# A change to a kernel

A Trainium2 kernel in Tile. Each change is traced through the code before it is run; then its result is given, and at the end why.

## The inputs

From the reference program:

~~~python
D_MODEL = 1024
BATCH = 1
SEQ = 256
DEPTH = 2
CHUNK = 128
N_SGU_GROUPS = 8
SGU_WIDTH = D_MODEL
SGU_GROUP = SGU_WIDTH // N_SGU_GROUPS
DIFF_HEAD_DIM = 64
N_DIFF_HEADS = D_MODEL // (2 * DIFF_HEAD_DIM)
DIFF_QK_WIDTH = N_DIFF_HEADS * 2 * DIFF_HEAD_DIM
DIFF_V_WIDTH = N_DIFF_HEADS * 2 * DIFF_HEAD_DIM
Q_BLOCK = 128
ROPE_THETA = 10000.0
N_BRANCH = 2
IN_WIDTH = 2 * SGU_WIDTH + 2 * DIFF_QK_WIDTH + DIFF_V_WIDTH + N_BRANCH * D_MODEL
SPLITS = [SGU_WIDTH, 2 * SGU_WIDTH, 2 * SGU_WIDTH + DIFF_QK_WIDTH,
          2 * SGU_WIDTH + 2 * DIFF_QK_WIDTH,
          2 * SGU_WIDTH + 2 * DIFF_QK_WIDTH + DIFF_V_WIDTH]
D_FF = 2816
ALPHA = (2.0 * DEPTH) ** 0.25
BETA = (8.0 * DEPTH) ** -0.25
LN_EPS = 1e-5
kernel_name = "hybrid_sgu_diffattn_macaron_deepnorm"
_drawn_inputs = setup_inputs
def setup_inputs(seed: int = 0) -> dict:
    key = jax.random.key(seed)
    ks = jax.random.split(key, 20)
    f32 = jnp.float32
    nrm = lambda k, shape, s: jax.random.normal(k, shape, f32) * s
    x = jax.random.normal(ks[0], (BATCH, SEQ, D_MODEL), f32)
    w_in = nrm(ks[1], (DEPTH, D_MODEL, IN_WIDTH), D_MODEL ** -0.5)
    gate_b = nrm(ks[2], (DEPTH, N_BRANCH, D_MODEL), 0.02)
    sgu_ln_g = 1.0 + nrm(ks[3], (DEPTH, SGU_WIDTH), 0.02)
    sgu_ln_b = nrm(ks[4], (DEPTH, SGU_WIDTH), 0.02)
    sgu_w = nrm(ks[5], (DEPTH, N_SGU_GROUPS, CHUNK, CHUNK), CHUNK ** -0.5)
    sgu_b = 1.0 + nrm(ks[6], (DEPTH, N_SGU_GROUPS, CHUNK), 0.02)
    lam = nrm(ks[7], (DEPTH, 4, DIFF_HEAD_DIM), 0.1)
    diff_ln_g = 1.0 + nrm(ks[8], (DEPTH, 2 * DIFF_HEAD_DIM), 0.02)
    w_branch = jnp.concatenate([
        nrm(ks[9], (DEPTH, 1, SGU_WIDTH, D_MODEL), BETA * SGU_WIDTH ** -0.5),
        nrm(ks[10], (DEPTH, 1, DIFF_V_WIDTH, D_MODEL), BETA * DIFF_V_WIDTH ** -0.5)], axis=1)
    w_out = nrm(ks[11], (DEPTH, D_MODEL, D_MODEL), BETA * D_MODEL ** -0.5)
    ffn_w1 = nrm(ks[12], (DEPTH, 2, D_MODEL, D_FF), D_MODEL ** -0.5)
    ffn_w3 = nrm(ks[13], (DEPTH, 2, D_MODEL, D_FF), D_MODEL ** -0.5)
    ffn_w2 = nrm(ks[14], (DEPTH, 2, D_FF, D_MODEL), BETA * D_FF ** -0.5)
    ln_g = 1.0 + nrm(ks[15], (DEPTH, 3, D_MODEL), 0.02)
    ln_b = nrm(ks[16], (DEPTH, 3, D_MODEL), 0.02)
    return {"x": x, "w_in": w_in, "gate_b": gate_b, "sgu_ln_g": sgu_ln_g,
            "sgu_ln_b": sgu_ln_b, "sgu_w": sgu_w, "sgu_b": sgu_b, "lam": lam,
            "diff_ln_g": diff_ln_g, "w_branch": w_branch, "w_out": w_out,
            "ffn_w1": ffn_w1, "ffn_w3": ffn_w3, "ffn_w2": ffn_w2,
            "ln_g": ln_g, "ln_b": ln_b}
def setup_inputs(seed=0):
    import zlib
    import numpy as np
    out = dict(_drawn_inputs(seed))
    spreads = {}
    factors = {'gate_b': 8.0,
     'sgu_ln_g': 161.768,
     'sgu_ln_b': 161.522,
     'sgu_b': 96.049,
     'lam': 3.78,
     'diff_ln_g': 33.259}
    for name, (base, spread) in spreads.items():
        noise = np.random.default_rng([zlib.crc32(name.encode()), seed]).standard_normal(out[name].shape)
        drawn = base * np.exp(spread * noise) if base else spread * noise
        out[name] = __import__('jax').numpy.asarray(drawn.astype(out[name].dtype))
    for name, factor in factors.items():
        out[name] = (out[name] * factor).astype(out[name].dtype)
    return out
~~~

## The kernel

This version passes the check below. Parts that the changes do not touch are left out, as marked.

~~~python
import math
from contextlib import ExitStack, contextmanager, nullcontext
import numpy as np
import concourse.bass as bass
import concourse.tile as tile
from concourse import mybir
from concourse._compat import with_exitstack
from concourse.masks import make_causal_mask, make_identity
F32 = mybir.dt.float32
F32R = mybir.dt.float32r
BF16 = mybir.dt.bfloat16
I32 = mybir.dt.int32
U16 = mybir.dt.uint16
AF = mybir.ActivationFunctionType
ALU = mybir.AluOpType
AX = mybir.AxisListType
P = 128
D = 1024
T = 256
NT = T // P
KT = D // P
DEPTH = 2
DFF = 2816
FT = DFF // P
NB = 5
FB = 4 * NB
FA = FB - 4
HEADS = 8
HD = 64
GROUPS = 8
ALPHA = (2.0 * DEPTH) ** 0.25
EPS = 1e-5
CH = 2048
HC = CH // 2
NEG = -1e30
TAIL = 8
ROPE_THETA = 10000.0
STEP = 1000
WARM = 37
BIG = 3e38
RAW, HL = 4, 8
RSQRT_START = -554050368.0
def lambda_init(layer):
    return 0.8 - 0.6 * math.exp(-0.3 * layer)
@with_exitstack
def trunk(ctx, tc, x, xT, w13a, w13b, w2, wb, wqk, wu, wg, wgr, wbr, wbrr, wo, gateb, gatebr, sgug, sgub, sguwT, sgubias, lam, diffg,
          lng, lnb, lngT, lnbT, cosT, sinT, out):
    nc = tc.nc
    V, A, G, PE = nc.vector, nc.scalar, nc.gpsimd, nc.tensor
    ctx.enter_context(tc.manual_schedule(engines={mybir.EngineType.PE}))
    const = ctx.enter_context(tc.tile_pool(name="const", bufs=1))
    raw_pool = ctx.enter_context(tc.tile_pool(name="raw", bufs=RAW))
    hi_pool = ctx.enter_context(tc.tile_pool(name="hi", bufs=HL))
    lo_pool = ctx.enter_context(tc.tile_pool(name="lo", bufs=HL))
    xs = ctx.enter_context(tc.tile_pool(name="xs", bufs=2))
    act = ctx.enter_context(tc.tile_pool(name="act", bufs=26))
    res = ctx.enter_context(tc.tile_pool(name="res", bufs=2))
    tmp = ctx.enter_context(tc.tile_pool(name="tmp", bufs=2))
    small = ctx.enter_context(tc.tile_pool(name="small", bufs=3))
    psum = ctx.enter_context(tc.tile_pool(name="psum", bufs=4, space=bass.MemoryType.PSUM))
    serial = [0]
    def name(s):
        serial[0] += 1
        return f"{s}_{serial[0]}"
    def bank():
        return psum.tile([P, 512], F32, tag="main", name=name("bank"))
    def side_bank():
        return psum.tile([P, 512], F32, tag="side", name=name("sbank"))
    def slots(s, n, dtype=F32):
        return [act.tile([P, 512], dtype, tag="slot", name=name(s)) for _ in range((n + 1) // 2)]
    def view(tiles, per=2):
        return lambda k: tiles[k // per][:, (k % per) * T : (k % per + 1) * T]
    def both(k):
        return x_cat[k // 4][:, k % 4]
    def parts(f):
        return (lambda k: f(k)[:, :T]), (lambda k: f(k)[:, T:])
    def t512(s, n=3):
        return tmp.tile([P, 512], F32, tag="main", name=name(s), bufs=n)
    def s512(s, n=4):
        return tmp.tile([P, 512], F32, tag="side", name=name(s), bufs=n)
    def sm(s, n, dtype=F32, bufs=2):
        return small.tile([P, n], dtype, tag=f"{s}{n}", name=name(s), bufs=bufs)
    chunk = [0]
    def step():
        chunk[0] += 1
        tc.cur_priority = chunk[0] * STEP
    tc.cur_priority = 0
    @contextmanager
    def soon():
        was = tc.cur_priority
        tc.cur_priority = max(0, was - 2 * STEP)
        yield
        tc.cur_priority = was
    clock = [0.0]
    tasks = []
    def beat(w):
        clock[0] += w
        for task in list(tasks):
            if task[0] <= clock[0]:
                turn(task)
    def turn(task):
        try:
            task[0] = clock[0] + next(task[1])
        except StopIteration:
            tasks.remove(task)
    def beside(task, delay):
        tasks.append([clock[0] + delay, task])
    def finish_tasks():
        while tasks:
            for task in list(tasks):
                turn(task)
    gate, behind_norm = [], [None]
    latest, added, emptied, silu, turned_by, loaded, spread = [None, None], [None], [None], [None], [None], [None], [None]
    def behind(ins):
        return tc.issue_after(ins) if ins is not None else nullcontext()
    def stream(src, width=CH, sub=HC, lent=(), after=(None, None)):
        step()
        raw = raw_pool.tile([P, CH], F32, tag="raw", name=name("raw"))
# ... lines 119 to 125 left out
        for o in range(0, width, HC):
            if o // HC in lent:
                hi, lo = ([act.tile([P, 512], F32R, tag="slot", name=name(n)) for _ in range(2)] for n in ("lhi", "llo"))
                at = [(hi[j], lo[j]) for j in range(2)]
            else:
                hi = hi_pool.tile([P, HC], F32R, tag="hi", name=name("whi"))
                lo = lo_pool.tile([P, HC], F32R, tag="lo", name=name("wlo"))
# ... lines 133 to 140 left out
        return out
    def planes(v):
        return v.bitcast(U16).rearrange("p (w c) -> p w c", w=2)
    def numbers(v):
        return v.bitcast(U16).rearrange("p (c w) -> p w c", w=2)
    def parted(src, out):
        for w in range(2):
            G.tensor_copy(out=planes(out)[:, w], in_=numbers(src)[:, w])
    def moved(src, out):
        return nc.sync.dma_start(out.bitcast(U16).rearrange("p (k t) -> p k t", t=P), src.bitcast(U16),
                                 transpose=True).ins
    def joined(src, out, eng):
        for w in range(2):
            eng.tensor_copy(out=numbers(out)[:, w], in_=planes(src)[:, w])
    def transposed(src, out, via, lead, first, second, eng):
        if lead:
            yield lead
        with behind(behind_norm[0] if lead else None):
            parted(src, out)
        yield first
        with behind(loaded[0]):
            moved(out, via)
        yield second
        joined(via, out, eng)
    def split(hi, lo, src):
        a = A.activation(hi, src, AF.Copy)
        return a.ins, V.tensor_tensor(out=lo, in0=src, in1=hi.bitcast(F32), op=ALU.subtract).ins
    def rsqrt(v, eps, mid=None):
        ve, y = sm("ve", 1), sm("yi", 1, I32)
        V.tensor_scalar(out=ve, in0=v, scalar1=eps, scalar2=None, op0=ALU.add)
        V.tensor_scalar(out=y, in0=ve.bitcast(I32), scalar1=-0.5, scalar2=RSQRT_START, op0=ALU.mult, op1=ALU.add)
        y = y.bitcast(F32)
        for e in (-26 / 27, -8 / 9, -2 / 3):
            a, z = sm("nwa", 1), sm("nwy", 1)
            V.tensor_scalar(out=a, in0=y, scalar1=y, scalar2=ve, op0=ALU.mult, op1=ALU.mult)
            last = V.tensor_scalar(out=z, in0=a, scalar1=3.0 * 2.0 ** e, scalar2=y, op0=ALU.subtract, op1=ALU.mult)
            if mid is not None:
                mid.append(last.ins)
            y = z
        return y
    def rsqrt4(v, scale):
        ve, y = sm("ve", 4), sm("yi", 4, I32)
        G.tensor_scalar(out=ve, in0=v, scalar1=scale, scalar2=None, op0=ALU.mult)
        G.tensor_scalar(out=y, in0=ve.bitcast(I32), scalar1=-0.5, scalar2=RSQRT_START, op0=ALU.mult, op1=ALU.add)
# ... lines 185 to 192 left out
        return y
    def three(ps, xh, xl, w_hi, w_lo, start, stop):
        for n, (w, xx) in enumerate([(w_hi, xh), (w_lo, xh), (w_hi, xl)]):
            PE.matmul(ps, xx, w, start=start and n == 0, stop=stop and n == 2)
    def gemm_a2(srcs, xc, zs, rs=lambda: s512("r"), scale=1.0):
        b, got = [], []
        for src in srcs:
            got += stream(src)
            for hi, _ in got[-2:]:
                b.append(bank())
                for k in range(KT):
                    PE.matmul(b[-1], hi[:, k * P : (k + 1) * P], xc(k), start=k == 0, stop=False)
                beat(0.65)
        for n, (_, lo) in enumerate(got):
            s = slice(n % 2 * T, (n % 2 + 1) * T)
            if n % 2 == 0:
                r, z = rs(), zs(n // 2)
            for k in range(KT):
                PE.matmul(b[n][:, :T], lo[:, k * P : (k + 1) * P], xc(k)[:, :T], start=False, stop=k == KT - 1)
            emptied[0] = A.activation(r[:, s], b[n][:, T:], AF.Copy, scale=scale).ins
            if scale == 1.0:
                a = V.tensor_tensor(out=z[:, s], in0=b[n][:, :T], in1=r[:, s], op=ALU.add)
            else:
                a = V.scalar_tensor_tensor(out=z[:, s], in0=b[n][:, :T], scalar=scale, in1=r[:, s], op0=ALU.mult,
                                           op1=ALU.add)
            added[0] = a.ins
            beat(0.35)
            if n % 2:
                yield n // 2, z
    def rows_b(ps, t, k0, piece, xh, xl, kts, c0=0, n=512, first=0):
        hi, lo = piece
        for j in range(2):
            k, o = k0 + j, j * 512 + c0
            wh, wl = (w[j][:, c0 : c0 + n] if isinstance(w, list) else w[:, o : o + n] for w in (hi, lo))
            three(ps[:, :n], xh(k)[:, t * P : (t + 1) * P], xl(k)[:, t * P : (t + 1) * P], wh, wl,
                  k == first, k == (first - 1) % kts)
        beat(n / 1024)
    def gemm_b(src, kts, xh, xl, done, tail=4, last=()):
        blocks = [[(bank(), c, n) for c, n in (last if t else ()) or ((0, 512),)] for t in range(NT)]
        held = []
        for c in range(0, kts, 4):
            nk = min(4, kts - c)
            for i, piece in enumerate(stream(src[:, c * 512 : (c + nk) * 512], nk * 512)):
                k = c + 2 * i
                if k >= kts - tail:
                    held.append((k, piece))
                    continue
                for t in range(NT):
                    for ps, o, n in blocks[t]:
                        rows_b(ps, t, k, piece, xh, xl, kts, o, n)
        for t in range(NT):
            for ps, o, n in blocks[t]:
                for k, piece in held:
                    rows_b(ps, t, k, piece, xh, xl, kts, o, n)
                done(t, ps[:, :n], o, n)
    def gemm_b2(srcs, xh, xl, done, norm=None, second=(0, 1)):
        lent, after = [()] * 4, [(None, None)] * 4
        if norm:
            lent = [(0, 1), (0,), (), ()]
            after[1:3] = (None, norm.ends[0]), (norm.ends[0], norm.ends[0])
        ps = [[bank() for _ in range(2)] for _ in range(NT)]
        got = [[None] * 4 for _ in range(2)]
        for t in range(NT):
            order = second if t else (0, 1)
            for c in order:
                if norm:
                    norm.ready(t, c)
                    after[3] = [norm.ends[1]] * 2
                for m in range(2):
                    n = 2 * c + m
                    if t == 0:
                        got[m][2 * c : 2 * c + 2] = stream(srcs[m][:, c * CH : (c + 1) * CH], sub=512, lent=lent[n],
                                                           after=after[n])
                    for i in range(2 * c, 2 * c + 2):
                        rows_b(ps[t][m], t, 2 * i, got[m][i], xh, xl, KT, first=order[0] * KT // 2)
            with behind(latest[0] if t == 0 else None):
                done(t, ps[t])
    def gemm_first(srcs, done):
        step()
        ps = [[bank() for _ in range(2)] for _ in range(NT)]
        raw = [[raw_pool.tile([P, CH], F32, tag="raw", name=name("raw")) for _ in range(2)] for _ in range(2)]
        for k0, nk in ((0, 1), (1, 1), (2, 1), (3, 1), (4, 2), (6, 2)):
            xr = slots("xraw", 2)[0][:, : nk * T]
            nc.sync.dma_start(xr, xT[:, k0 * T : (k0 + nk) * T])
            c, k = k0 // 4, k0 % 4
            if nk == 2 or k % 2 == 0:
                w = [[p.tile([P, HC], F32R, tag=n, name=name("w" + n)) for p, n in ((hi_pool, "hi"), (lo_pool, "lo"))]
                     for _ in range(2)]
            for m in range(2):
                (A if k0 + m == 0 else nc.sync).dma_start(raw[c][m][:, k * 512 : (k + nk) * 512],
                                                          srcs[m][:, k0 * 512 : (k0 + nk) * 512])
            x = x_cat[c][:, k : k + nk]
            split(x[:, :, :T], x[:, :, T:], xr.rearrange("p (k t) -> p k t", k=nk))
            ws = [[[v[:, (k + j) % 2 * 512 : (k + j) % 2 * 512 + 512] for v in w[m]] for m in range(2)]
                  for j in range(nk)]
            for j in range(nk):
                for m in range(2):
                    split(*ws[j][m], raw[c][m][:, (k + j) * 512 : (k + j + 1) * 512])
            end = k0 + nk == KT
            for ts in ((0,), (1,)) if end else ((0, 1),):
                for j in range(nk):
                    for m in range(2):
                        hi, lo = ws[j][m]
                        for y, o in ((hi, 0), (hi, T), (lo, 0)):
                            for t in ts:
                                PE.matmul(ps[t][m], x[:, j, o + t * P : o + (t + 1) * P], y,
                                          start=k0 + j == 0 and o == 0 and y is hi,
                                          stop=k0 + j == KT - 1 and y is lo)
                        beat(0.25 * len(ts))
                if end:
                    done(ts[0], ps[ts[0]])
    warm = const.tile([P, P], BF16, name="warm")
    V.memset(warm, 0.0)
    A.activation(sm("first", 1), warm[:, :1], AF.Silu)
    b = side_bank()
    for _ in range(WARM):
        PE.matmul(b[:, :P], warm, warm, start=True, stop=True)
    x_cat = [xs.tile([P, 4, 512], F32R, tag="x", name=name("x")) for _ in range(2)]
    ident = const.tile([P, P], F32, name="ident")
    make_identity(nc, ident)
    mask = const.tile([P, T], F32, name="mask")
    cos_t = const.tile([P, T], F32, name="cos_t")
    sin_t = const.tile([P, T], F32, name="sin_t")
    dgs = const.tile([P, DEPTH], F32, name="dgs")
    gbh = const.tile([P, DEPTH, 2, KT], F32, name="gbh")
    ln_g, ln_b = (const.tile([P, DEPTH, 3, KT], F32, name=n) for n in ("ln_g", "ln_b"))
    neg_lam = []
    x_tok = [res.tile([P, D], F32, tag="y", name=name("xtok")) for _ in range(NT)]
    def setup(after):
# ... lines 322 to 324 left out
        for dst, src in ((x_tok[0], x[:P, :]), (x_tok[1], x[P:, :]), (cos_t, cosT), (sin_t, sinT), (dgs, diffg),
# ... lines 326 to 329 left out
            V.tensor_copy(first[:, :1], after)
            G.dma_start(dst, src)
        yield 12
        with behind(added[0]):
            V.tensor_scalar(out=gbh, in0=gbh, scalar1=0.5, scalar2=None, op0=ALU.mult)
        pr = s512("lampr").rearrange("p (l f d) -> p l f d", l=DEPTH, f=4)[:, :, :2]
        for j in range(2):
            with behind(added[0]):
                V.tensor_tensor(out=pr[:, :, j], in0=lam_t[:, :, 2 * j], in1=lam_t[:, :, 2 * j + 1], op=ALU.mult)
        ls = const.tile([P, DEPTH, 2], F32, name="ls")
        V.tensor_reduce(out=ls, in_=pr, op=ALU.add, axis=AX.X)
        A.activation(ls, ls, AF.Exp)
        for l in range(DEPTH):
            nl = const.tile([P, 1], F32, name=f"neg_lam{l}")
            V.tensor_scalar(out=nl, in0=ls[:, l, 1:2], scalar1=ls[:, l, 0:1], scalar2=-lambda_init(l),
                            op0=ALU.subtract, op1=ALU.add)
            neg_lam.append(nl)
            with behind(added[0]):
                V.tensor_scalar(out=dgs[:, l : l + 1], in0=dgs[:, l : l + 1], scalar1=1.0 - lambda_init(l),
                                scalar2=None, op0=ALU.mult)
    def bc_load(src, after):
        t = res.tile([P, D], F32, tag="bc", name=name("bc"), bufs=2)
        V.tensor_copy(t[:, :1], after)
        spread[0] = G.dma_start(t, src.partition_broadcast(P)).ins
        return t
    class Norm:
        def __init__(self, l, i, scale, eps, after, last=False):
            self.scale, self.eps, self.last, self.done = scale, eps, last, set()
            self.ends, self.xhi, self.xlo, self.mid = [None] * NT, {}, {}, []
            self.gT, self.bT = (v[:, l, i] for v in (ln_g, ln_b))
            self.y = x_tok
            self.group = 256 if last else 512
            self.st = [sm("st", D // self.group * 6, bufs=2) for _ in range(NT)]
            self.g, self.b = bc_load(lng[l, i], after), bc_load(lnb[l, i], after)
            if last:
                A.activation(self.g, self.g, AF.Copy, scale=-0.5)
                self.minus = s512("minus")
                A.activation(self.minus[:, :P], ident, AF.Copy, scale=-1.0)
                self.eps_t = self.minus[:, 2 * P : 2 * P + 1]
                V.memset(self.eps_t, eps)
                with behind(silu[0]):
                    A.activation(sm("first", 1), mask[:, :1], AF.Sqrt)
            else:
                self.via = []
                self.x = [xs.tile([P, 4, 512], F32R, tag="x", name=name("x")) for _ in range(2)]
        def part(self, t, c, ps):
            s = slice(c, c + ps.shape[1])
            with behind(self.xlo.get((0, 0))):
                V.scalar_tensor_tensor(out=self.y[t][:, s], in0=self.y[t][:, s], scalar=self.scale, in1=ps,
                                       op0=ALU.mult, op1=ALU.add)
            for o in range(s.start, s.stop, self.group):
                g = o // self.group * 6
                V.bn_stats(out=self.st[t][:, g : g + 6], in_=self.y[t][:, o : o + self.group])
            if self.last and t == NT - 1 and s.stop < D:
                V.tensor_tensor(out=self.y[t][:, s], in0=self.y[t][:, s], in1=self.g[:, s], op=ALU.mult)
        def finish(self, t, waits):
            y = self.y[t]
            mv = sm("mv", 2)
            V.bn_aggr(out=mv, in_=self.st[t])
            if not self.last:
                r = rsqrt(mv[:, 1:2], self.eps, self.mid if t else None)
                for s in (slice(512, D), slice(0, 512)):
                    self.ends[t] = V.tensor_scalar(out=y[:, s], in0=y[:, s], scalar1=mv[:, 0:1], scalar2=r,
                                                   op0=ALU.subtract, op1=ALU.mult).ins
                beside(self.turned(t, waits), 0)
                self.via.append(s512("nvia"))
                if t == 0:
                    parted(y[:, 512:], self.via[t])
                else:
                    for n in range(NT):
                        beside(self.sent(n), (1.2, 3.2)[n])
                return
            cuts = [slice(*c) for c in ((768, D), (512, 768), (0, 512))]
            ve, sd, r, a = (sm(n, 1) for n in ("ve", "nwy", "nwa", "nwy"))
            G.tensor_scalar(out=ve, in0=mv[:, 1:2], scalar1=self.eps, scalar2=None, op0=ALU.add)
            A.activation(sd, mv[:, 1:2], AF.Sqrt, bias=self.eps_t)
            rows = [y[:, s] for s in cuts]
            if t == NT - 1:
                rows[1:] = [side_bank()[:, : s.stop - s.start] for s in cuts[1:]]
                for b, s in zip(rows[1:], cuts[1:]):
                    PE.matmul(b, ident, y[:, s], start=True, stop=False)
                diag = self.minus[:, P : 2 * P]
                A.activation(diag, self.minus[:, :P], AF.Copy, scale=mv[:, 0:1])
                for b, s in zip(rows[1:], cuts[1:]):
                    PE.matmul(b, diag, self.g[:, s], start=False, stop=True)
            for s in cuts[: 1 if t == NT - 1 else 3]:
                V.scalar_tensor_tensor(out=y[:, s], in0=y[:, s], scalar=mv[:, 0:1], in1=self.g[:, s],
                                       op0=ALU.subtract, op1=ALU.mult)
            V.reciprocal(out=r, in_=sd)
            V.tensor_scalar(out=a, in0=r, scalar1=r, scalar2=ve, op0=ALU.mult, op1=ALU.mult)
            V.tensor_scalar(out=r, in0=a, scalar1=3.0, scalar2=r, op0=ALU.subtract, op1=ALU.mult)
            for n, (s, v) in enumerate(zip(cuts, rows)):
                V.scalar_tensor_tensor(out=y[:, s], in0=v, scalar=r, in1=self.b[:, s], op0=ALU.mult, op1=ALU.add)
                (nc.sync, A)[n % 2].dma_start(out[t * P : (t + 1) * P, s], y[:, s])
        def turned(self, t, wait):
            yield wait
            self.done.add((t, 0))
            b = side_bank()
            for k in range(4):
                PE.transpose(b[:, k * P : (k + 1) * P], self.y[t][:, k * P : (k + 1) * P], ident)
            self.affine(t, 0, b, s512("xf"), 4)
            yield (9, 8.2)[t]
            with behind(self.xlo[1, 1]):
                for v, op in ((self.g, ALU.mult), (self.b, ALU.add)):
                    V.tensor_tensor(out=self.y[t], in0=self.y[t], in1=v, op=op)
        def sent(self, t):
            p, v = self.via[t], s512("ntwo")
            with behind(loaded[0]):
                gate.append([3, moved(p, v)])
            yield (0.2, 1.7)[t]
            self.done.add((t, 1))
            with soon():
                A.activation(numbers(p)[:, 0], planes(v)[:, 0], AF.Copy)
                behind_norm[0] = G.tensor_copy(out=numbers(p)[:, 1], in_=planes(v)[:, 1]).ins
            self.affine(t, 1, p, p, 2)
            if t == 0:
                with soon():
                    p, y = self.via[1], self.y[1][:, 512:]
                    A.activation(planes(p)[:, 0], numbers(y)[:, 0], AF.Copy)
                    G.tensor_copy(out=planes(p)[:, 1], in_=numbers(y)[:, 1])
        def affine(self, t, h, src, xf, n):
            with soon():
                for k in range(0, 4, n):
                    for j in range(k, k + n):
                        s, f = slice(j * P, (j + 1) * P), slice(h * 4 + j, h * 4 + j + 1)
                        A.activation(xf[:, s], src[:, s], AF.Identity, scale=self.gT[:, f], bias=self.bT[:, f])
                    hi, lo = (self.x[h][:, k : k + n, o + t * P : o + (t + 1) * P] for o in (0, T))
                    with behind(self.mid[1] if (t, h) == (0, 1) else None):
                        last = split(hi, lo, xf[:, k * P : (k + n) * P].rearrange("p (k t) -> p k t", k=n))
            self.xhi[t, h], self.xlo[t, h] = last
            if (t, h) == (1, 1):
                latest[:] = last
        def ready(self, t, h):
            assert (t, h) in self.done, (t, h)
        def close(self):
            nonlocal x_cat
            if not self.last:
                x_cat = self.x
            return self
    def ffn(l, f, i, norm, last=False):
        xh, xl = parts(both)
        h_hi = [act.tile([P, 512], F32R, tag="slot", name=name("hhi")) for _ in range(FT // 2)]
        h_lo = [act.tile([P, 512], F32R, tag="slot", name=name("hlo")) for _ in range(FT // 2)]
        hh, hl = view(h_hi), view(h_lo)
        def front(n, wait):
            def done(t, ps):
                pool, tag = ((act, "val"), (res, "bc"))[n % 2]
                p = pool.tile([P, D], F32, tag=tag, name=name("planes"), bufs=2).rearrange("p (w c) -> p w c", w=2)
                s = p[:, 1]
                with behind(norm.xhi[1, 0] if norm and (n, t) == (0, 0) else None):
                    silu[0] = A.activation(s, ps[0], AF.Silu).ins
                added[0] = V.tensor_tensor(out=s, in0=s, in1=ps[1], op=ALU.mult).ins
                beside(turned(n, t, s, p, wait[t]), 0)
                if norm is None and (n, t) == (1, 0):
                    beside(setup(s[:, :1]), 0)
            return done
        def turned(n, t, s, p, wait):
            lead = 3.5 if n == 0 and norm else 0
            yield from transposed(s, p[:, 0], p[:, 1], lead, wait - lead, 0.6, G)
            x = p[:, 0].rearrange("p (k t) -> p k t", k=4)
            yield 0.6
            for j in range(2):
                k = (n * 4 if n < NB - 1 else FT - 4) // 2 + j
                hi, lo = (v[k].rearrange("p (k t) -> p k t", k=2)[:, :, t * P : (t + 1) * P] for v in (h_hi, h_lo))
                f = x[:, 2 * j : 2 * j + 2]
                with behind(silu[0]):
                    A.activation(hi, f, AF.Copy)
                with behind(added[0]):
                    V.tensor_tensor(out=lo, in0=f, in1=hi.bitcast(F32), op=ALU.subtract)
        for n in range(NB):
            srcs = [w13b[l, f, m * NB + n] for m in range(2)]
            if n == 0 and norm is None:
                gemm_first(srcs, front(n, (10.3, 10.3)))
            else:
                gemm_b2(srcs, xh, xl, front(n, (13.3, 10.3)), norm=norm if n == 0 else None)
        for j in range(FA, FT - 4, 2):
            for m, z in gemm_a2([w13a[l, f, j - FA + m] for m in range(2)], both, lambda m: t512("silu")):
                s = z[:, :T]
                silu[0] = A.activation(s, s, AF.Silu).ins
                V.tensor_tensor(out=s, in0=s, in1=z[:, T:], op=ALU.mult)
                split(hh(j + m), hl(j + m), s)
        ln = Norm(l, i, 2.0 * ALPHA, 4.0 * EPS, s[:, :1], last)
        gemm_b(w2[l, f, 0], FT, hh, hl, lambda t, p, c, n: ln.part(t, 0, p))
        def done(t, p, c, n):
            ln.part(t, 512 + c, p)
            if c + n == 512:
                ln.finish(t, (2, 2.2)[t])
        gemm_b(w2[l, f, 1], FT, hh, hl, done, tail=14, last=((0, 256), (256, 256)) if last else ())
        return ln.close()
    def mixer(l, i, norm):
        xh, xl = parts(both)
        V_, VAL_ = 0, 1
        val = [act.tile([P, 2, 512], F32, tag="val", name=name("val"), bufs=2) for _ in range(NT)]
        def got_val(t, ps):
            for h in range(2):
                A.activation(val[t][:, h], ps[h], AF.Copy)
        gemm_b2([wb[l, VAL_, 0], wb[l, VAL_, 1]], xh, xl, got_val, norm=norm)
        hb = slots("hb", 2 * KT, F32R)
        def rope(src, scale):
            (_, z), = gemm_a2([src], both, lambda m: slots("z", 2)[0], lambda: t512("r"), scale)
            sw, r = t512("swap"), slots("qk", 2)[0]
            for h in range(2):
                nc.sync.dma_start(sw[h::2, :], z[1 - h :: 2, :])
            r3, z3, s3 = (v.rearrange("p (j t) -> p j t", j=2) for v in (r, z, sw))
            c, s = (v.unsqueeze(1).to_broadcast([P, 2, T]) for v in (cos_t, sin_t))
            V.tensor_tensor(out=r3, in0=z3, in1=c, op=ALU.mult)
            turned_by[0] = G.tensor_tensor(out=s3, in0=s3, in1=s, op=ALU.mult).ins
            def rest():
                with behind(added[0]):
                    V.tensor_tensor(out=r, in0=r, in1=sw, op=ALU.add)
                yield 0
            beside(rest(), 1.55)
            return r
        def attend(hp, qT, kT):
# ... lines 544 to 546 left out
            def rows(z, m, j, o, n):
                return z[m * HD : (m + 1) * HD, j * T + o : j * T + o + n]
            def scores(t):
                nk = (t + 1) * P
                banks = [side_bank() for _ in range(2)]
                for j in range(2):
                    for m in range(2):
                        PE.matmul(banks[m][:, j * nk : (j + 1) * nk], rows(qT, m, j, t * P, P), rows(kT, m, j, 0, nk),
                                  start=True, stop=True)
                return banks
            def exps(t, banks):
                nk = (t + 1) * P
                pp = []
                for m in range(2):
                    o = m * 4 + t * 2
                    p = s512("pp", 4)[:, : 2 * nk]
                    for j in range(2):
                        s, a = slice(j * nk, (j + 1) * nk), slice(o + j, o + j + 1)
                        V.tensor_tensor_reduce(out=p[:, s], in0=banks[m][:, s], in1=mask[:, T - nk :], scale=-1.0,
                                               scalar=BIG, op0=ALU.add, op1=ALU.min, accum_out=mx[:, a])
                        A.activation(p[:, s], p[:, s], AF.Exp, bias=mx[:, a], scale=-1.0, accum_out=sums[:, a])
                    pp.append(p)
                return pp
            def less(t, pp, out):
                nk = (t + 1) * P
                for j in range(2):
                    s = slice(j * nk, (j + 1) * nk)
                    V.scalar_tensor_tensor(out=out[:, s], in0=pp[1][:, s], scalar=c4[:, t * 2 + j : t * 2 + j + 1],
                                            in1=pp[0][:, s], op0=ALU.mult, op1=ALU.add)
                return out
# ... lines 577 to 648 left out
        def gate_rows(br):
            gr = [slots("gr", 2)[0] for _ in range(NT)]
            grow.append(gr)
            def done(t, ps, c, n):
                added[0] = V.tensor_tensor(out=gr[t], in0=ps, in1=gbias[:, br * 512 : (br + 1) * 512], op=ALU.add).ins
                emptied[0] = A.activation(gr[t], gr[t], AF.Tanh, scale=0.5).ins
            gemm_b(wgr[l, br, 0], KT, xh, xl, done, tail=TAIL)
        def gate_columns(br):
            gt = slots("gate", KT // 2)
            gates.append(gt)
            for c in range(KT // 4):
                (_, b), = gemm_a2([wg[l, br, c]], both, lambda m: t512("gz"), lambda: t512("r"))
                for n in range(2):
                    s, k = slice(n * T, (n + 1) * T), KT // 2 + c * 2 + n
                    A.activation(gt[c][:, s], b[:, s], AF.Tanh, scale=0.5, bias=gbh[:, l, br, k : k + 1])
# ... lines 664 to 668 left out
        def u_part(gps):
            for gp in gps:
                uu = slots("u", 2)[0]
                us.append(uu)
                (_, uu), = gemm_a2([wu[l, gp]], both, lambda m: uu)
                A.activation(uu, uu, AF.Gelu)
        u_part((0, 1))
        vg = [act.tile([P, 2, 512], F32, tag="val", name=name("vg"), bufs=2) for _ in range(NT)]
        vst = [sm("vst", 12, bufs=2) for _ in range(NT)]
        for h in range(2):
            def got_v(t, ps, c, n):
                A.activation(vg[t][:, h], ps, AF.Gelu)
                V.bn_stats(out=vst[t][:, h * 6 : h * 6 + 6], in_=vg[t][:, h])
            gemm_b(wb[l, V_, h], KT, xh, xl, got_v)
        def settle():
            for t in range(NT):
                mv = sm("mv", 2)
                V.bn_aggr(out=mv, in_=vst[t])
                r = rsqrt(mv[:, 1:2], EPS)
                for h in range(2):
                    s = slice(h * 512, h * 512 + 512)
                    V.scalar_tensor_tensor(out=vg[t][:, h], in0=vg[t][:, h], scalar=mv[:, 0:1], in1=g_bc[:, s],
                                            op0=ALU.subtract, op1=ALU.mult)
                    V.scalar_tensor_tensor(out=vg[t][:, h], in0=vg[t][:, h], scalar=r, in1=b_bc[:, s],
                                            op0=ALU.mult, op1=ALU.add)
                    yield 1
# ... lines 695 to 722 left out
        for gp in range(GROUPS // 2):
            beside(spatial(gp), 7.4 + 1.1 * gp)
        u_part((2, 3))
        m_hi, m_lo = [], []
        def branch_rows(br, h):
            def done(t, ps, c, n):
                g = grow[br][t]
                a = V.scalar_tensor_tensor(out=g, in0=g, scalar=1.0, in1=ps, op0=ALU.add, op1=ALU.mult)
                if br == 0:
                    a = V.tensor_tensor(out=g, in0=g, in1=grow[1][t], op=ALU.add)
                    beside(turned(t, g, grow[1][t]), 0)
                added[0] = a.ins
            gemm_b(wbrr[l, br, 0], KT, lambda k: h[k][:, :T], lambda k: h[k][:, T:], done, tail=8)
        def turned(t, g, p):
            if t == 0:
                parted(g, p)
            else:
                A.activation(planes(p)[:, 0], numbers(g)[:, 0], AF.Copy)
                G.tensor_copy(out=planes(p)[:, 1], in_=numbers(g)[:, 1])
            yield (3.7, 4.6)[t]
            with behind(loaded[0]):
                moved(p, g)
            joined(g, p, G)
            if t:
                yield 0.9
            for j in range(2):
                hi, lo = (v[j].rearrange("p (k t) -> p k t", k=2)[:, :, t * P : (t + 1) * P] for v in (m_hi, m_lo))
                f = p.rearrange("p (k t) -> p k t", k=4)[:, 2 * j : 2 * j + 2]
                with behind(settled[0] if t else emptied[0]):
                    A.activation(hi, f, AF.Copy)
                with behind(settled[1] if t else added[0]):
                    V.tensor_tensor(out=lo, in0=f, in1=hi.bitcast(F32), op=ALU.subtract)
        def branch_columns(br, h, groups):
            for cs in groups:
                for n, b in gemm_a2([wbr[l, br, c] for c in cs], lambda k: h[k], lambda m: t512("bz")):
                    g = gates[br][cs[n]]
                    V.scalar_tensor_tensor(out=g, in0=g, scalar=1.0, in1=b, op0=ALU.add, op1=ALU.mult)
                    yield cs[n], g
        branch_rows(1, hb)
        for _ in branch_columns(1, hb, ((0, 1),)):
            pass
        m_hi += slots("mhi", KT, F32R)
        m_lo += slots("mlo", KT, F32R)
        branch_rows(0, ha)
        for c, m in branch_columns(0, ha, ((0,), (1,))):
            V.tensor_tensor(out=m, in0=m, in1=gates[1][c], op=ALU.add)
            settled = split(m_hi[KT // 4 + c], m_lo[KT // 4 + c], m)
        ln = Norm(l, i, 2.0 * ALPHA, 4.0 * EPS, m[:, :1])
        def done(t, ps):
            for h in range(2):
                ln.part(t, h * 512, ps[h])
            ln.finish(t, (2, 2.2)[t])
        gemm_b2([wo[l, 0], wo[l, 1]], view(m_hi), view(m_lo), done, second=(1, 0))
        return ln.close()
    norm = None
    for l in range(DEPTH):
        norm = ffn(l, 0, 0, norm)
        norm = mixer(l, 1, norm)
        norm = ffn(l, 1, 2, norm, last=l == DEPTH - 1)
_INS = ["x", "xT", "w13a", "w13b", "w2", "wb", "wqk", "wu", "wg", "wgr", "wbr", "wbrr", "wo", "gateb", "gatebr", "sgug",
        "sgub", "sguwT", "sgubias", "lam", "diffg", "lng", "lnb", "lngT", "lnbT", "cosT", "sinT"]
def _layout(i):
    c = np.ascontiguousarray
    L = DEPTH
    f = {k: np.asarray(v) for k, v in i.items()}
    x = f["x"].reshape(T, D)
    o = {"x": x, "xT": c(x.reshape(T, KT, P).transpose(2, 1, 0)).reshape(P, KT * T)}
    def cols(w):
        k, n = w.shape[-2:]
        w = w.reshape(*w.shape[:-2], k // P, P, n // P, P)
        a = w.ndim
        return w.transpose(*range(a - 4), a - 2, a - 3, a - 4, a - 1)
    def pairs(w):
        w = cols(w)
        lead = w.shape[:-4]
        n = w.shape[-4]
        w = w.reshape(*lead, n // 2, 2, P, KT, P)
        a = w.ndim
        return c(w.transpose(*range(a - 4), a - 3, a - 4, a - 2, a - 1)).reshape(*lead, n // 2, P, CH)
    def halves(w):
        k, n = w.shape[-2:]
        w = w.reshape(*w.shape[:-2], k // P, P, n // 512, 512)
        a = w.ndim
        w = c(w.transpose(*range(a - 4), a - 2, a - 3, a - 4, a - 1))
        return w.reshape(*w.shape[:-2], (k // P) * 512)
    w13 = f["ffn_w1"], f["ffn_w3"]
    a, b = FA * P, (FT - 4) * P
    o["w13a"] = c(np.stack([cols(w[..., a:b]) for w in w13], axis=4)).reshape(L, 2, FT - FB, P, CH)
    o["w13b"] = c(np.concatenate([halves(np.concatenate([w[..., :a], w[..., b:]], axis=-1)) for w in w13], axis=2))
    o["w2"] = halves(f["ffn_w2"])
    u, v, q, k, val, ga, gb = (f["w_in"][:, :, s * D : (s + 1) * D] for s in range(7))
    o["wb"] = np.stack([halves(w) for w in (v, val)], axis=1)
    q, k = (w.reshape(L, D, -1, 2, HD // 2).swapaxes(-1, -2).reshape(w.shape) for w in (q, k))
    o["wqk"] = np.stack([pairs(w) for w in (q, k)], axis=2)
    o["wu"] = pairs(u)
    o["wg"] = np.stack([pairs(w[..., 512:]) for w in (ga, gb)], axis=1)
    o["wgr"] = np.stack([halves(w[..., :512]) for w in (ga, gb)], axis=1)
    o["wbr"] = pairs(f["w_branch"][..., 512:])
    o["wbrr"] = halves(f["w_branch"][..., :512])
    o["gatebr"] = c(f["gate_b"].reshape(L, 2, D)[..., :512]).reshape(L, D)
    o["wo"] = halves(f["w_out"])
# ... lines 824 to 836 left out
    for k, a, b in (("cosT", cs, cs), ("sinT", -sn, sn)):
        o[k] = c(np.tile(np.stack([a, b], axis=1).reshape(HD, T), (2, 1)))
    return o
def kernel(**inputs):
# ... lines 841 to 845 left out
    for n in _INS:
        a = np.ascontiguousarray(arrays[n])
        feed[f"in_{n}"] = a
        args.append(nc.dram_tensor(f"in_{n}", a.shape, mybir.dt.from_np(a.dtype), kind="ExternalInput").ap())
    out = nc.dram_tensor("out_x", (T, D), F32, kind="ExternalOutput").ap()
# ... lines 851 to 855 left out
~~~

## The check

Each version is built for the chip and then run in the instruction-level simulator with its race detector on. The run must end, and the outputs must be finite and agree with the reference within bounds. A version can fail by a data race, a semaphore race, a deadlock, NaN or inf, wrong values, a read of memory that it has not written, or a refusal by the build. The simulator fills memory that was never written with NaN and refuses most reads of bytes that still belong to an earlier tile. Tile gives a tile its slot at its first write; tiles of one tag take their slots in the order in which the code first writes them, while other ready work may be reordered; a deadlock over slots is found when the kernel is built.

## Change 1, to the kernel above

~~~diff
--- before.py
+++ after.py
@@ -245,7 +245,7 @@
                 for k, piece in held:
                     rows_b(ps, t, k, piece, xh, xl, kts, o, n)
                 done(t, ps[:, :n], o, n)
-    def gemm_b2(srcs, xh, xl, done, norm=None, second=(0, 1)):
+    def gemm_b2(srcs, xh, xl, done, norm=None, second=(0, 1), each=None):
         lent, after = [()] * 4, [(None, None)] * 4
         if norm:
             lent = [(0, 1), (0,), (), ()]
@@ -265,6 +265,8 @@
                                                            after=after[n])
                     for i in range(2 * c, 2 * c + 2):
                         rows_b(ps[t][m], t, 2 * i, got[m][i], xh, xl, KT, first=order[0] * KT // 2)
+                    if each and c == order[1]:
+                        each(t, m, ps[t][m])
             with behind(latest[0] if t == 0 else None):
                 done(t, ps[t])
     def gemm_first(srcs, done):
@@ -374,7 +376,7 @@
                 self.x = [xs.tile([P, 4, 512], F32R, tag="x", name=name("x")) for _ in range(2)]
         def part(self, t, c, ps):
             s = slice(c, c + ps.shape[1])
-            with behind(self.xlo.get((0, 0))):
+            with behind(self.xlo.get((0, 0)) if c else None):
                 V.scalar_tensor_tensor(out=self.y[t][:, s], in0=self.y[t][:, s], scalar=self.scale, in1=ps,
                                        op0=ALU.mult, op1=ALU.add)
             for o in range(s.start, s.stop, self.group):
@@ -388,16 +390,23 @@
             V.bn_aggr(out=mv, in_=self.st[t])
             if not self.last:
                 r = rsqrt(mv[:, 1:2], self.eps, self.mid if t else None)
-                for s in (slice(512, D), slice(0, 512)):
+                halves = slice(0, 512), slice(512, D)
+                if t:
+                    self.via += [t512("nvia") for _ in halves]
+                for h in (0, 1) if t else (1, 0):
+                    s = halves[h]
                     self.ends[t] = V.tensor_scalar(out=y[:, s], in0=y[:, s], scalar1=mv[:, 0:1], scalar2=r,
                                                    op0=ALU.subtract, op1=ALU.mult).ins
-                beside(self.turned(t, waits), 0)
-                self.via.append(s512("nvia"))
+                    if t:
+                        self.ends[t] = self.plane(V, t, h, 1)
                 if t == 0:
-                    parted(y[:, 512:], self.via[t])
+                    self.via.append(s512("nvia"))
+                    for w in range(2):
+                        self.ends[t] = self.plane(V, 0, 1, w)
+                    beside(self.turned(waits), 0)
                 else:
-                    for n in range(NT):
-                        beside(self.sent(n), (1.2, 3.2)[n])
+                    beside(self.sent(), 1.2)
+                    beside(self.tokens(1), 10.8)
                 return
             cuts = [slice(*c) for c in ((768, D), (512, 768), (0, 512))]
             ve, sd, r, a = (sm(n, 1) for n in ("ve", "nwy", "nwa", "nwy"))
@@ -421,41 +430,59 @@
             for n, (s, v) in enumerate(zip(cuts, rows)):
                 V.scalar_tensor_tensor(out=y[:, s], in0=v, scalar=r, in1=self.b[:, s], op0=ALU.mult, op1=ALU.add)
                 (nc.sync, A)[n % 2].dma_start(out[t * P : (t + 1) * P, s], y[:, s])
-        def turned(self, t, wait):
+        def plane(self, eng, t, h, w):
+            p, y = planes(self.via[2 * t + h - 1])[:, w], numbers(self.y[t][:, h * 512 : (h + 1) * 512])[:, w]
+            return (A.activation(p, y, AF.Copy) if eng is A else eng.tensor_copy(out=p, in_=y)).ins
+        def turned(self, wait):
             yield wait
-            self.done.add((t, 0))
             b = side_bank()
             for k in range(4):
-                PE.transpose(b[:, k * P : (k + 1) * P], self.y[t][:, k * P : (k + 1) * P], ident)
-            self.affine(t, 0, b, s512("xf"), 4)
-            yield (9, 8.2)[t]
+                PE.transpose(b[:, k * P : (k + 1) * P], self.y[0][:, k * P : (k + 1) * P], ident)
+            self.affine(0, 0, b, s512("xf"), (4,))
+            yield 9
+            yield from self.tokens(0)
+        def tokens(self, t):
             with behind(self.xlo[1, 1]):
                 for v, op in ((self.g, ALU.mult), (self.b, ALU.add)):
                     V.tensor_tensor(out=self.y[t], in0=self.y[t], in1=v, op=op)
-        def sent(self, t):
-            p, v = self.via[t], s512("ntwo")
+            yield 0
+        def sent(self):
+            two = [s512("ntwo")]
             with behind(loaded[0]):
-                gate.append([3, moved(p, v)])
-            yield (0.2, 1.7)[t]
-            self.done.add((t, 1))
+                gate.append([3, moved(self.via[0], two[0])])
+            yield 0.2
+            self.affine(0, 1, self.via[0], self.via[0], (2, 2), two[0])
             with soon():
-                A.activation(numbers(p)[:, 0], planes(v)[:, 0], AF.Copy)
-                behind_norm[0] = G.tensor_copy(out=numbers(p)[:, 1], in_=planes(v)[:, 1]).ins
-            self.affine(t, 1, p, p, 2)
-            if t == 0:
-                with soon():
-                    p, y = self.via[1], self.y[1][:, 512:]
-                    A.activation(planes(p)[:, 0], numbers(y)[:, 0], AF.Copy)
-                    G.tensor_copy(out=planes(p)[:, 1], in_=numbers(y)[:, 1])
-        def affine(self, t, h, src, xf, n):
+                for h in range(2):
+                    self.plane(A, 1, h, 0)
+            yield 0.4
+            two += [s512("ntwo") for _ in range(2)]
+            for h in range(2):
+                last = moved(self.via[1 + h], two[1 + h])
+            gate.append([2, last])
+            yield 0.7
+            self.affine(1, 0, self.via[1], self.via[1], (1, 1, 2), two[1])
+            yield 1.7
+            self.affine(1, 1, self.via[2], self.via[2], (2, 2), two[2])
+        def affine(self, t, h, src, xf, pieces, two=None):
+            self.done.add((t, h))
+            k = 0
             with soon():
-                for k in range(0, 4, n):
+                for n in pieces:
+                    if two is not None and k % 2 == 0:
+                        for w in range(2):
+                            i, o = planes(two)[:, w, k * P : (k + 2) * P], numbers(src)[:, w, k * P : (k + 2) * P]
+                            if w:
+                                behind_norm[0] = G.tensor_copy(out=o, in_=i).ins
+                            else:
+                                A.activation(o, i, AF.Copy)
                     for j in range(k, k + n):
                         s, f = slice(j * P, (j + 1) * P), slice(h * 4 + j, h * 4 + j + 1)
                         A.activation(xf[:, s], src[:, s], AF.Identity, scale=self.gT[:, f], bias=self.bT[:, f])
                     hi, lo = (self.x[h][:, k : k + n, o + t * P : o + (t + 1) * P] for o in (0, T))
-                    with behind(self.mid[1] if (t, h) == (0, 1) else None):
+                    with behind(self.mid[0] if (t, h) == (0, 1) else None):
                         last = split(hi, lo, xf[:, k * P : (k + n) * P].rearrange("p (k t) -> p k t", k=n))
+                    k += n
             self.xhi[t, h], self.xlo[t, h] = last
             if (t, h) == (1, 1):
                 latest[:] = last
@@ -513,7 +540,7 @@
         def done(t, p, c, n):
             ln.part(t, 512 + c, p)
             if c + n == 512:
-                ln.finish(t, (2, 2.2)[t])
+                ln.finish(t, 1.9)
         gemm_b(w2[l, f, 1], FT, hh, hl, done, tail=14, last=((0, 256), (256, 256)) if last else ())
         return ln.close()
     def mixer(l, i, norm):
@@ -522,7 +549,8 @@
         val = [act.tile([P, 2, 512], F32, tag="val", name=name("val"), bufs=2) for _ in range(NT)]
         def got_val(t, ps):
             for h in range(2):
-                A.activation(val[t][:, h], ps[h], AF.Copy)
+                with behind(norm.xhi[1, 0]):
+                    A.activation(val[t][:, h], ps[h], AF.Copy)
         gemm_b2([wb[l, VAL_, 0], wb[l, VAL_, 1]], xh, xl, got_val, norm=norm)
         hb = slots("hb", 2 * KT, F32R)
         def rope(src, scale):
@@ -768,11 +796,8 @@
             V.tensor_tensor(out=m, in0=m, in1=gates[1][c], op=ALU.add)
             settled = split(m_hi[KT // 4 + c], m_lo[KT // 4 + c], m)
         ln = Norm(l, i, 2.0 * ALPHA, 4.0 * EPS, m[:, :1])
-        def done(t, ps):
-            for h in range(2):
-                ln.part(t, h * 512, ps[h])
-            ln.finish(t, (2, 2.2)[t])
-        gemm_b2([wo[l, 0], wo[l, 1]], view(m_hi), view(m_lo), done, second=(1, 0))
+        gemm_b2([wo[l, 0], wo[l, 1]], view(m_hi), view(m_lo), lambda t, ps: ln.finish(t, 1.9), second=(1, 0),
+                each=lambda t, h, ps: ln.part(t, h * 512, ps))
         return ln.close()
     norm = None
     for l in range(DEPTH):
~~~

### Trace

1. Hunks in order.
 - `gemm_b2` gains `each=None`, and calls `each(t, m, ps[t][m])` when `c == order[1]`.
 - `part` applies its issue edge only for nonzero `c`.
 - `finish`: token block 1 takes two `t512("nvia")` tiles (tag "main", 3 slots) and reverses its half order. VectorE writes the planes, token block 0 included. `sent` and `tokens(1)` are queued once each.
 - `plane`, `turned`, `tokens`, `sent` and `affine` are rewritten: block (1,0) now goes by DMA transpose instead of PE, and three `ntwo` tiles come from tag "side" (4 slots).
 - `finish(t, 1.9)` in `ffn` and the mixer; `got_val` gains an edge on `norm.xhi[1, 0]`; `wo` uses `each`.

2. Is the PSUM sum complete when `each` reads it? For t=0, order is (0,1), `first=0`, and stop falls at k=(0-1)%8=7. At c=1 the pieces i=2,3 cover k=4..7, so bank `ps[0][0]` has stopped before `each(0,0)`. For t=1, order is (1,0), `first=4`, and stop falls at k=3. At c=0 the pieces i=0,1 cover k=0..3. Both are complete. PE then writes `ps[t][1]`, a different tile and so a different bank, while VectorE reads `ps[t][0]`. `finish` still follows both `part` calls through `done`, so all `bn_stats` slices exist.

3. Plane indices. `plane` uses `self.via[2 * t + h - 1]`: (0,1) gives 0, (1,0) gives 1, (1,1) gives 2. Token block 0 appends one tile in its `finish`; block 1 appends two later. The list therefore has the right members at each use. The code in `finish(1)` writes plane w=1 of via[1] and via[2] on VectorE; `sent` step 2 writes w=0 on ScalarE through `self.plane(A, 1, h, 0)`. For these two, only step 3 issues `moved`. For via[0], VectorE writes both w=0 and w=1 in `finish(0)`. Each source is whole before its transpose, so no NaN bytes enter.

4. The beat clock, since `ready` asserts and dictionary lookups depend on it. Mixer case: let `finish(0)` be at 0. The t=1 pass has 8 `rows_b` calls of 0.5. At 0.5 `turned` yields 1.9, due 2.4; at 2.5 it runs `affine(0,0,...)`, which adds (0,0). `finish(1)` is at 4.0 and `sent` is due 5.2. The next `gemm_b2` starts with `ready(0,0)`: present. Beats 4.5, 5.0, 5.5: step 1 at 5.5, due 5.7. At 6.0 step 2 adds (0,1), and `ready(0,1)` follows that fourth beat: present. Step 3 is due 6.4, runs 6.5. Then due 7.2, run 7.5: adds (1,0). The t=0 pass ends at 8.0, where `xhi[1, 0]` is read: present. `affine(1,1)` is due 9.2, runs 9.5; `ready(1,1)` comes after beat 10.0: present.

5. The `ffn` case differs in `tail=14`: seven held pieces give 3.5 between the two finishes. `turned` still runs at 2.5, before 3.5. After `finish(1)` the offsets are the same: 1.5, 2.0, 2.5, 3.5 and 5.5, against needs at 2.0, 4.0, 4.0 and 6.0. The tight one is (0,1): it is due at 1.7 and runs in the beat at 2.0, before `ready`. The margin of 0.3 is far beyond float drift.

6. `tokens` reads `self.xlo[1, 1]`. `tokens(1)` is due 10.8 after `finish(1)`, later than 5.5. `tokens(0)` in the mixer case resumes at 2.5+9=11.5, after 9.5; in the `ffn` case at 11.5, after 9.0. No KeyError arises.

7. Could the "bc" slots lock? The norm's g and b hold both until `tokens(1)`. The first competing `planes` tile in `ffn` is at n=1, t=0. From `finish(1)`: n=0 takes 8.0, the n=1 first pass ends at 12.0, and `tokens(1)` is emitted at 11.0. So the multiplies are written before the tile that needs their slot. In the mixer the later broadcast load is in omitted lines; the removed code emitted this work at +11.5 after `finish(1)` in the mixer-ending norm (0.5, then 2.2, then 8.2), so +11.0 is no later.

8. Tag "side": via[0], `xf`, `two[0]`, `two[1]`, `two[2]` are five tiles on four slots. At worst the fifth reuses via[0]. Its last accessors are in `affine(0,1)`, emitted in step 2, while `two[1]` and `two[2]` are first written in step 3. `affine(0,1)` needs `moved` into `two[0]` and the VectorE edge `self.mid[0]`, both already emitted. No accessor of via[0] needs the fifth tile, so there is no cycle.

9. Tag "main": via[1] and via[2] occupy two of three. Before them lie `silu` or `bz` tiles, consumed before `finish(1)`. After them `rope` wants `r` and then `swap`; the latter waits for `affine(1,0)`, which was emitted before and does not depend on rope. This closes as well.

10. Values in `affine`. Pieces (1,1,2): k=0 joins columns 0..255, handles j=0; k=1 has no join, j=1; k=2 joins 256..511, j=2,3. Pieces (2,2) join at k=0 and k=2. Piece (4,) for (0,0) has `two=None` and reads the PE bank. After `moved`, the first four 128-column groups are the low plane and the next four the high, so `planes(two)[:, w, ...]` and `numbers(src)[:, w, ...]` agree. Column `h * 4 + j` selects the matching gain and bias. The join overwrites `src` only after its transpose read; that is a tracked dependency of the tile.

11. New operands: VectorE `tensor_copy` on uint16 SBUF views. The Trainium skill gives VectorE fp32 internal arithmetic exact below 2^24, so 16-bit halves survive; ScalarE already made such copies. No narrow PSUM write is involved. All `moved` transposes are issued from SP, so they form one stream, and the skill's corruption rule concerns two streams.

12. New edges. `got_val` goes behind an ScalarE instruction already emitted at +3.5, and nothing in `affine(1,0)` waits for `val`. In `part`, dropping the edge for c=0 removes an order hint only; `y[t]` data dependencies remain. `ends` now hold VectorE plane copies; `plane` returns `.ins`, the same kind as before. The use of `gate` and `after` inside `stream` is left out; the count falls from 3 to 2 for the later pair.

13. Weighing. The riskiest new access is the transpose of via[1] and via[2] with planes from two engines, closed by `self.plane(A, 1, h, 0)` preceding `moved(self.via[1 + h], two[1 + h])`. The riskiest schedule point, five side tiles on four slots, closes by emission order. No fault was found; the version is expected to pass, with residual doubt in the omitted `stream` lines.

Verdict before the run: it passes the check (chance of passing: 84 in 100).

### Result

The version passed the check.

## Why change 1 passed

A near version read memory that it had not written, or went out of bounds:

~~~text
RuntimeError: Attempt to read data for sbuf tensor nvia_273_1696 (id: 260) accessed memory that's potentially conflicting with
  - silu_182_1168 (line 78, id: 174)
~~~

From that version to this one:

~~~diff
--- before.py
+++ after.py
@@ -432,5 +432,5 @@
                 (nc.sync, A)[n % 2].dma_start(out[t * P : (t + 1) * P, s], y[:, s])
         def plane(self, eng, t, h, w):
-            p, y = planes(self.via[t + h - 1])[:, w], numbers(self.y[t][:, h * 512 : (h + 1) * 512])[:, w]
+            p, y = planes(self.via[2 * t + h - 1])[:, w], numbers(self.y[t][:, h * 512 : (h + 1) * 512])[:, w]
             return (A.activation(p, y, AF.Copy) if eng is A else eng.tensor_copy(out=p, in_=y)).ins
         def turned(self, wait):
~~~

Each norm but the last now has three transpose buffers, and the change could most easily have broken in the index that pairs a source half with its buffer: `planes(self.via[2 * t + h - 1])`. The three `plane` cases, (t,h) = (0,1), (1,0) and (1,1), give 0, 1 and 2. So every buffer gets both 16-bit planes: via[0] from VectorE twice, via[1] and via[2] from VectorE (w=1) in `finish` and ScalarE (w=0) in `sent`. All of these writes are emitted before the `moved(...)` that reads the buffer.

The near version had `t + h - 1`, which gives 0, 0 and 1. Token block 1's first half then overwrote via[0], its second half went to via[1], and no line wrote via[2] before `moved(self.via[1 + h], two[1 + h])` reads it at h = 1; the join in `affine(1, 1, ...)` writes it only afterwards.

The message reports a read of an `nvia` tile conflicting with a `silu` tile. Both `t512("nvia")` and `t512("silu")` use tag "main", while via[0] comes from `s512`, so the tile is via[1] or via[2]. The near version writes both planes of via[1] before its read, which leaves via[2], whose bytes still belonged to the earlier tile; the message itself does not give the index. The deciding rule comes from the check: the simulator refuses most reads of bytes that still belong to an earlier tile, and the read by this `moved` is one of them. The damage to via[0]'s own values was not run to a comparison.

On a chip. No chip run of this version is shown, and a pass in the simulator leaves that open.

The trace in hindsight. Step 3 decided it, computing indices 0, 1 and 2 and finding both planes written before the transpose; step 13 picked that same access as the riskiest. The pass settles, for the simulator, the doubts about the five "side" tiles on four slots (step 8), the "main" tiles (step 9) and the `ready` assertions (steps 4 and 5). Two places rested on left-out lines: step 7 on the mixer's broadcast load, where the +11.5 quoted is for the mixer-ending norm and not the one live in the mixer, and step 12 on `gate` inside `stream`.

To carry over. When a change grows a list of staging buffers and computes the index from two loop variables, tabulate the index for every pair that is used and check that each buffer is written in full before it is read, and by one pair only.
